# A change to a kernel

A Trainium2 kernel in Tile. Each change is traced through the code before it is run; then its result is given, and at the end why.

## The inputs

From the reference program:

~~~python
D_MODEL = 1024
BATCH = 1
SEQ = 512
DEPTH = 1
CHUNK = 64
MIX_WIDTH = D_MODEL
CONV_W = MIX_WIDTH // 2
LRU_W = MIX_WIDTH - CONV_W
N_CONV_HEADS = 8
N_LRU_HEADS = 8
CONV_HD = CONV_W // N_CONV_HEADS
LRU_HD = LRU_W // N_LRU_HEADS
SHORT_CONV_K = 3
LRU_CONV_K = 4
LRU_C = 8.0
N_IN = 3 * CONV_W + 2 * LRU_W
PEER_HEADS = 8
PEER_TOPK = 16
N_KEYS = 128
N_EXPERTS = N_KEYS * N_KEYS
PEER_DK = 128
PEER_DK_HALF = PEER_DK // 2
PEER_BLOCK = 128
EPS = 1e-6
kernel_name = "hybrid_conv_rglru_peer_adaln_block"
_drawn_inputs = setup_inputs
def setup_inputs(seed: int = 0) -> dict:
    key = jax.random.key(seed)
    ks = jax.random.split(key, 24)
    f32 = jnp.float32
    L = DEPTH
    def nrm(k, shape, scale):
        return jax.random.normal(k, shape, f32) * scale
    a8 = jax.random.uniform(ks[13], (L, N_LRU_HEADS, LRU_HD), f32, 0.9, 0.999)
    a_base = a8 ** (1.0 / LRU_C)
    lru_lambda = jnp.log(a_base) - jnp.log1p(-a_base)
    return {
        "x": nrm(ks[0], (BATCH, SEQ, D_MODEL), 1.0),
        "c": nrm(ks[1], (BATCH, D_MODEL), 1.0),
        "w_ada": nrm(ks[2], (L, D_MODEL, 6 * D_MODEL), 0.5 * D_MODEL ** -0.5),
        "b_ada": nrm(ks[3], (L, 6 * D_MODEL), 0.02),
        "norm1_g": 1.0 + nrm(ks[4], (L, D_MODEL), 0.02),
        "w_in": nrm(ks[5], (L, D_MODEL, N_IN), D_MODEL ** -0.5),
        "conv_a_w": nrm(ks[6], (L, SHORT_CONV_K, CONV_W), SHORT_CONV_K ** -0.5),
        "conv_b_w": nrm(ks[7], (L, LRU_CONV_K, LRU_W), LRU_CONV_K ** -0.5),
        "conv_b_b": nrm(ks[8], (L, LRU_W), 0.02),
        "w_r": nrm(ks[9], (L, N_LRU_HEADS, LRU_HD, LRU_HD), LRU_HD ** -0.5),
        "b_r": nrm(ks[10], (L, N_LRU_HEADS, LRU_HD), 0.02),
        "w_i": nrm(ks[11], (L, N_LRU_HEADS, LRU_HD, LRU_HD), LRU_HD ** -0.5),
        "b_i": nrm(ks[12], (L, N_LRU_HEADS, LRU_HD), 0.02),
        "lru_lambda": lru_lambda,
        "gn_a": 1.0 + nrm(ks[14], (L, CONV_W), 0.02),
        "gn_b": 1.0 + nrm(ks[15], (L, LRU_W), 0.02),
        "w_out": nrm(ks[16], (L, MIX_WIDTH, D_MODEL), MIX_WIDTH ** -0.5),
        "norm2_g": 1.0 + nrm(ks[17], (L, D_MODEL), 0.02),
        "w_q": nrm(ks[18], (L, D_MODEL, PEER_HEADS * PEER_DK), D_MODEL ** -0.5),
        "sub_keys": nrm(ks[19], (L, PEER_HEADS, 2, N_KEYS, PEER_DK_HALF), PEER_DK_HALF ** -0.5),
        "expert_u": nrm(ks[20], (L, N_EXPERTS, D_MODEL), D_MODEL ** -0.5),
        "expert_v": nrm(ks[21], (L, N_EXPERTS, D_MODEL), PEER_HEADS ** -0.5),
        "final_g": 1.0 + nrm(ks[22], (D_MODEL,), 0.02),
    }
def setup_inputs(seed=0):
    import zlib
    import numpy as np
    out = dict(_drawn_inputs(seed))
    spreads = {}
    factors = {'norm1_g': 5.495,
     'conv_b_b': 3.281,
     'b_r': 53.912,
     'b_i': 48.931,
     'gn_a': 22.112,
     'gn_b': 53.321,
     'norm2_g': 29.417,
     'final_g': 22.299}
    for name, (base, spread) in spreads.items():
        noise = np.random.default_rng([zlib.crc32(name.encode()), seed]).standard_normal(out[name].shape)
        drawn = base * np.exp(spread * noise) if base else spread * noise
        out[name] = __import__('jax').numpy.asarray(drawn.astype(out[name].dtype))
    for name, factor in factors.items():
        out[name] = (out[name] * factor).astype(out[name].dtype)
    return out
~~~

## The kernel

This version passes the check below. Parts that the changes do not touch are left out, as marked.

~~~python
from contextlib import ExitStack, nullcontext
from itertools import chain
import concourse.bass as bass
import concourse.tile as tile
from concourse import mybir
from concourse._compat import with_exitstack
F32 = mybir.dt.float32
FR = mybir.dt.float32r
F16 = mybir.dt.float16
I32 = mybir.dt.int32
U32 = mybir.dt.uint32
AF = mybir.ActivationFunctionType
OP = mybir.AluOpType
AX = mybir.AxisListType
T = 512
D = 1024
KB = 8
NT = 4
NE = 128
EPS = 1e-6
SMALL = {}
_off = 0
# ... lines 23 to 26 left out
NSMALL = _off
@with_exitstack
def block_kernel(ctx, tc, xT, small, w_ada, b_ada, w_in, w_r, w_i, w_out, w_q, keys, uT, u, v, final_g, out, dbg=None):
    nc = tc.nc
    dbg = dbg or {}
    PS = bass.MemoryType.PSUM
    const = ctx.enter_context(tc.tile_pool(name="const", bufs=1))
    persist = ctx.enter_context(tc.tile_pool(name="persist", bufs=1))
    wring = ctx.enter_context(tc.tile_pool(name="wring", bufs=2))
    dram = ctx.enter_context(tc.tile_pool(name="dram", bufs=1, space=bass.MemoryType.DRAM))
    def sm(name, lo=0, n=None):
        o, w = SMALL[name]
        return small_sb[:, o + lo:o + lo + (w if n is None else n)]
    small_sb = const.tile([128, NSMALL], F32, name="small_sb")
    nc.sync.dma_start(small_sb, small)
    ii = const.tile([128, 128], I32, name="ii")
    nc.gpsimd.iota(ii, pattern=[[1, 128]], base=0, channel_multiplier=-1)
    ident = const.tile([128, 128], F32, name="ident")
    nc.vector.tensor_scalar(ident, ii, 0.0, None, op0=OP.is_equal)
    iota = const.tile([128, 128], F32, name="iota")
    nc.gpsimd.iota(iota, pattern=[[1, 128]], base=0, channel_multiplier=0, allow_small_or_imprecise_dtypes=True)
    ones = const.tile([128, 1], F32, name="ones")
    nc.vector.memset(ones, 1.0)
    hind = const.tile([128, 2], F32, name="hind")
    nc.vector.memset(hind, 0.0)
    for s in range(2):
        nc.vector.memset(hind[64 * s:64 * s + 64, s:s + 1], 1.0)
    h2h = persist.tile([128, KB, T], FR, name="h2h")
    h2l = persist.tile([128, KB, T], FR, name="h2l")
    def load_w(src):
        raw = wring.tile([128, KB, 128], F32, name="wraw", bufs=3)
        nc.sync.dma_start(raw, src)
        return raw
    def split_w(raw):
        hi = wring.tile([128, KB, 128], FR, name="whi", bufs=WB)
        lo = wring.tile([128, KB, 128], FR, name="wlo", bufs=WB)
        nc.scalar.activation(hi, raw, AF.Copy)
        anchor[0] = nc.vector.tensor_sub(lo, raw, hi.bitcast(F32)).ins
        return hi, lo
    anchor = [None]
    act_anchor = [None]
    pe_anchor = [None]
    def mm3(ps, hi, lo, xh, xl, ks, first, last):
        for k in ks:
            nc.tensor.matmul(ps, hi[:, k, :], xh(k), start=first and k == ks[0], stop=False)
            nc.tensor.matmul(ps, hi[:, k, :], xl(k), start=False, stop=False)
            pe_anchor[0] = nc.tensor.matmul(ps, lo[:, k, :], xh(k), start=False, stop=last and k == ks[-1]).ins
    pro = ExitStack()
    pers2 = pro.enter_context(tc.tile_pool(name="pers2", bufs=1))
    xs = pers2.tile([128, KB, T], F32, name="xs")
    for k in range(0, KB, 2):
        nc.sync.dma_start(xs[:, k:k + 2, :], xT[k * 128:(k + 2) * 128, :].rearrange("(k p) t -> p k t", p=128))
    keys_sb = pers2.tile([128, 8, 128], F32, name="keys_sb")
    psA = pro.enter_context(tc.tile_pool(name="psA", bufs=1, space=PS))
    psZ = pro.enter_context(tc.tile_pool(name="psZ", bufs=1, space=PS))
    sq_pool = pro.enter_context(tc.tile_pool(name="sq", bufs=2))
    sqa = pers2.tile([128, T], F32, name="sqa")
    adac = const.tile([128, 48], F32, name="adac")
    tiny = const.tile([128, 4, 16], F32, name="tiny")
    def rsqrt_small(dst, src, scale, n):
        m = const.tile([128, 64], F32, name="rs_m")[:, :n]
        t = const.tile([128, 64], F32, name="rs_t")[:, :n]
        nc.vector.tensor_scalar(m, src, scale, EPS, op0=OP.mult, op1=OP.add)
        nc.scalar.activation(t, m, AF.Sqrt)
        nc.vector.reciprocal(dst, t)
        nc.vector.tensor_mul(t, dst, dst)
        nc.vector.tensor_mul(t, t, m)
        nc.vector.tensor_scalar(t, t, -0.5, 1.5, op0=OP.mult, op1=OP.add)
        nc.vector.tensor_mul(dst, dst, t)
    grow = None
    adx = ExitStack()
    ada_pool = adx.enter_context(tc.tile_pool(name="ada", bufs=2, side="right"))
    if True:
        def ada_group(g, early=None):
            pr = psA.tile([128, T], F32, name="ps_row")
            nc.vector.memset(pr, 0.0)
            for k in range(KB):
                wt = (early if early and k < 6 else ada_pool).tile([128, 2048], F32, name="wada")
# ... lines 105 to 108 left out
            row = ada_pool.tile([128, T], F32, name="row", bufs=2)
            nc.scalar.activation(row, pr, AF.Copy)
            pc = psA.tile([128, 4, 128], F32, name="ps_row")
# ... lines 112 to 118 left out
        cs = const.tile([128, KB], F32, name="cs")
        nc.scalar.activation(cs, sm("c"), AF.Silu)
        pst = psA.tile([128, NT], F32, name="ps_col")
        def stat(src, first, last):
            for t in range(NT):
                nc.tensor.matmul(pst[:, t:t + 1], src[:, t * 128:(t + 1) * 128], ones,
                                 start=first and t == 0, stop=last and t == NT - 1, skip_group_check=True)
        def sq_sum(k):
            if k == 0:
                nc.scalar.activation(sqa, xs[:, 0, :], AF.Square)
                return
            sq = sq_pool.tile([128, T], F32, name="sq")
            nc.scalar.activation(sq, xs[:, k, :], AF.Square)
            if k < KB - 1:
                nc.vector.tensor_add(sqa, sqa, sq)
            else:
                stat(sqa, True, False)
                stat(sq, False, True)
        def rows_of(ps, rstd):
            for t in range(NT):
                nc.tensor.matmul(ps[:, t * 128:(t + 1) * 128], rstd[:, t:t + 1].to_broadcast([128, 128]), ident,
                                 start=True, stop=True)
        for k in range(KB):
            sq_sum(k)
        rstd1 = const.tile([128, NT], F32, name="rstd1")
        rsqrt_small(rstd1, pst, 1.0 / D, NT)
        psr = psA.tile([128, T], F32, name="ps_rs")
        rows_of(psr, rstd1)
        a0 = ExitStack()
        ada0 = a0.enter_context(tc.tile_pool(name="ada0", bufs=6))
        xn1 = ada0.tile([128, KB, T], F32, name="xn1", bufs=1)
# ... lines 150 to 152 left out
        sp = const.tile([128, 4], F32, name="sp")
        l4 = const.tile([128, 8, 4], F32, name="l4")
# ... lines 155 to 177 left out
        A1 = const.tile([128, KB], F32, name="A1")
        nc.vector.scalar_tensor_tensor(A1, adac[:, 8:16], 1.0, sm("n1g"), op0=OP.add, op1=OP.mult)
        h1h, h1l = h2h, h2l
        def modulate(t1, k, A, B, hh, hl, full=None):
            f = sq_pool.tile([128, T], F32, name="mfull")
            nc.vector.tensor_scalar(f, t1, A[:, k:k + 1], B[:, k:k + 1], op0=OP.mult, op1=OP.add)
            nc.scalar.activation(hh[:, k, :], t1, AF.Identity, scale=A[:, k:k + 1], bias=B[:, k:k + 1])
            nc.vector.tensor_sub(hl[:, k, :], f, hh[:, k, :].bitcast(F32))
            if full is not None:
                full(k, f)
# ... lines 188 to 190 left out
    g2d = dram.tile([2, 512], F32, name="g2d")
    mx = ExitStack()
    mixp = mx.enter_context(tc.tile_pool(name="mixp", bufs=1))
    ybuf_h = mixp.tile([128, KB, T], FR, name="ybuf_h")
    ybuf_l = mixp.tile([128, KB, T], FR, name="ybuf_l")
    bd = mixp.tile([128, 2, 4, 128], F32, name="bd")
# ... lines 197 to 211 left out
    mix = mx.enter_context(tc.tile_pool(name="mix", bufs=1))
# ... lines 213 to 215 left out
    for cb in range(4):
        order += [12 + cb, 16 + cb]
    for cb in range(4):
        order += [4 + cb, 8 + cb, cb]
    raws = {}
    def zblock(n, name):
        i = order.index(n)
        for j in range(i, min(i + 3, len(order))):
            if order[j] not in raws:
                raws[order[j]] = load_w(w_in[order[j]])
        hi, lo = split_w(raws[n])
        ps = psZ.tile([128, T], F32, name=name, bufs=3)
        mm3(ps, hi, lo, hx, lx, range(KB), True, True)
        return ps
    def head_norm(y, yoff, gname):
        ph = psA.tile([128, NT, 4, 2], F32, name="ps_col")
        for cb in range(4):
            sq = sq_pool.tile([128, T], F32, name="sq")
            nc.scalar.activation(sq, y[:, cb, :], AF.Square)
            for t in range(NT):
                nc.tensor.matmul(ph[:, t, cb, :], sq[:, t * 128:(t + 1) * 128], hind, start=True, stop=True)
        rs = const.tile([128, 32], F32, name="rs_h")
        rsqrt_small(rs, ph.rearrange("p a b c -> p (a b c)"), 1.0 / 64, 32)
        rsv = rs.rearrange("p (a b c) -> p a b c", a=NT, b=4)
        for cb in range(4):
            pr = psA.tile([128, T], F32, name="ps_row")
            for t in range(NT):
                for s in range(2):
                    nc.tensor.matmul(pr[64 * s:64 * s + 64, t * 128:(t + 1) * 128],
                                     rsv[:, t, cb, s:s + 1].to_broadcast([128, 64]), ident, start=True, stop=True)
            yn = sq_pool.tile([128, T], F32, name="mfull")
            nc.vector.scalar_tensor_tensor(yn, y[:, cb, :], sm(gname, cb, 1), pr, op0=OP.mult, op1=OP.mult)
            nc.scalar.activation(ybuf_h[:, yoff + cb, :], yn, AF.Copy)
            nc.vector.tensor_sub(ybuf_l[:, yoff + cb, :], yn, ybuf_h[:, yoff + cb, :].bitcast(F32))
            if "yn" in dbg:
                nc.sync.dma_start(dbg["yn"][yoff + cb], yn)
    yb = mix.tile([128, 4, T], F32, name="yb")
    xpad = mix.tile([128, T + 3], F32, name="xpad")
    nc.vector.memset(xpad[:, 0:3], 0.0)
    vpad = mix.tile([128, T + 2], F32, name="vpad")
    nc.vector.memset(vpad[:, 0:2], 0.0)
    for cb in range(4):
        px = zblock(12 + cb, "ps_z")
        if cb == 0:
            next(ada_it)
        mt = lambda n: mix.tile([128, T], F32, name=n)
        nc.scalar.activation(xpad[:, 3:], px, AF.Copy)
        xc = mt("xc")
        nc.scalar.activation(xc, px, AF.Identity, scale=sm("cbw", cb * 4 + 3, 1), bias=sm("cbb", cb, 1))
        for k in range(3):
            nc.vector.scalar_tensor_tensor(xc, xpad[:, k:k + T], sm("cbw", cb * 4 + k, 1), xc, op0=OP.mult, op1=OP.add)
        pgr = zblock(16 + cb, "ps_z")
        pg = psZ.tile([128, T], F32, name="ps_g", bufs=2)
        nc.tensor.matmul(pg, bd[:, 0, cb, :], xc, start=True, stop=True)
        pi = psZ.tile([128, T], F32, name="ps_g", bufs=2)
        nc.tensor.matmul(pi, bd[:, 1, cb, :], xc, start=True, stop=True)
        r = mt("r")
        nc.scalar.activation(r, pg, AF.Sigmoid, bias=sm("br", cb, 1))
        ig = mt("ig")
        nc.scalar.activation(ig, pi, AF.Sigmoid, bias=sm("bi", cb, 1))
        s = mt("s")
        nc.scalar.activation(s, r, AF.Tanh, scale=sp[:, cb:cb + 1])
# ... lines 278 to 280 left out
        a = mt("a")
        nc.vector.tensor_scalar(a, q, 2.0, -1.0, op0=OP.mult, op1=OP.add)
        nc.scalar.activation(s, s, AF.Sqrt)
        nc.vector.tensor_mul(xc, xc, ig)
        nc.vector.tensor_mul(xc, xc, s)
        nc.vector.scalar_tensor_tensor(xc, xc, 2.0, q, op0=OP.mult, op1=OP.mult)
        h = mt("h")
        nc.vector.tensor_tensor_scan(h, a, xc, 0.0, op0=OP.mult, op1=OP.add)
        x2 = mt("x2")
        nc.scalar.activation(x2, pgr, AF.Square)
        gr = mt("gr")
        nc.scalar.activation(gr, pgr, AF.Copy)
        nc.vector.tensor_scalar(x2, x2, 0.044715, 1.0, op0=OP.mult, op1=OP.add)
        nc.vector.tensor_mul(x2, x2, gr)
        nc.scalar.activation(x2, x2, AF.Tanh, scale=0.7978845608028654)
        nc.vector.scalar_tensor_tensor(x2, x2, 1.0, gr, op0=OP.add, op1=OP.mult)
        nc.vector.scalar_tensor_tensor(yb[:, cb, :], x2, 0.5, h, op0=OP.mult, op1=OP.mult)
        if cb in (1, 3):
            next(ada_it)
    ya = mix.tile([128, 4, T], F32, name="ya")
    for cb in range(4):
        pc = zblock(4 + cb, "ps_z")
        cg = mix.tile([128, T], F32, name="r")
        nc.scalar.activation(cg, pc, AF.Copy)
        pxa = zblock(8 + cb, "ps_z")
        nc.vector.tensor_mul(vpad[:, 2:], pxa, cg)
        acc = mix.tile([128, T], F32, name="ig")
        nc.scalar.activation(acc, vpad[:, 2:], AF.Copy, scale=sm("caw", cb * 3 + 2, 1))
        for k in range(2):
            nc.vector.scalar_tensor_tensor(acc, vpad[:, k:k + T], sm("caw", cb * 3 + k, 1), acc, op0=OP.mult, op1=OP.add)
        pb = zblock(cb, "ps_z")
        nc.vector.tensor_mul(ya[:, cb, :], acc, pb)
        if cb == 0:
            head_norm(yb, 4, "gnb")
    head_norm(ya, 0, "gna")
    pst = psA.tile([128, NT], F32, name="ps_col")
    kord = [4, 5, 6, 7, 0, 1, 2, 3]
    oraw = {0: load_w(w_out[0]), 1: load_w(w_out[1])}
    for m in range(KB):
        if m + 2 < KB:
            oraw[m + 2] = load_w(w_out[m + 2])
        hi, lo = split_w(oraw[m])
        ps = psZ.tile([128, T], F32, name="ps_z", bufs=3)
        mm3(ps, hi, lo, lambda k: ybuf_h[:, k, :], lambda k: ybuf_l[:, k, :], kord, True, True)
        nc.vector.scalar_tensor_tensor(xs[:, m, :], ps, adac[:, 16 + m:17 + m], xs[:, m, :], op0=OP.mult, op1=OP.add)
        sq_sum(m)
    mx.close()
    adx.close()
    rstd2 = const.tile([128, NT], F32, name="rstd2")
    rsqrt_small(rstd2, pst, 1.0 / D, NT)
    psr2 = psA.tile([128, T], F32, name="ps_rs")
    rows_of(psr2, rstd2)
    A2 = const.tile([128, KB], F32, name="A2")
    nc.vector.scalar_tensor_tensor(A2, adac[:, 32:40], 1.0, sm("n2g"), op0=OP.add, op1=OP.mult)
    def full2(k, f):
        if "h2" in dbg:
            nc.sync.dma_start(dbg["h2"][k], f)
    h2n = persist.tile([128, D], F32, name="h2n")
    def full2(k, f):
        if "h2" in dbg:
            nc.sync.dma_start(dbg["h2"][k], f)
        if k % 4 == 0:
            tp_cur[0] = psZ.tile([128, 4, 128], F32, name="ps_g", bufs=2)
        nc.tensor.transpose(tp_cur[0][:, k % 4, :], f[:, 0:128], ident)
        if k % 4 == 3:
            nc.scalar.activation(h2n[:, (k - 3) * 128:(k + 1) * 128], tp_cur[0], AF.Copy)
    tp_cur = [None]
    qraw = {0: load_w(w_q[0]), 1: load_w(w_q[1])}
    for k in range(KB):
        t1 = sq_pool.tile([128, T], F32, name="mt1")
        nc.vector.tensor_mul(t1, xs[:, k, :], psr2)
        modulate(t1, k, A2, adac[:, 24:32], h2h, h2l, full2)
    if "x1" in dbg:
        nc.sync.dma_start(dbg["x1"], xs)
    if "adac" in dbg:
        nc.sync.dma_start(dbg["adac"], adac)
    ep = ExitStack()
    sel = ctx.enter_context(tc.tile_pool(name="sel", bufs=1, side="right"))
    ring = ctx.enter_context(tc.tile_pool(name="ring", bufs=1, side="right"))
    scp = ep.enter_context(tc.tile_pool(name="scp", bufs=1, side="right"))
    top = scp.tile([128, NT, 8, 2, 16], F32, name="top")
    ti = scp.tile([128, NT, 8, 2, 16], U32, name="ti")
    def top16(best, where, s, width):
        rep = scp.tile([128, 128], F32, name="rep", bufs=2)[:, :width]
        nc.vector.max(out=best[:, 0:8], in_=s)
        nc.vector.max_index(out=where[:, 0:8], in_max=best[:, 0:8], in_values=s)
        nc.vector.match_replace(out=rep, in_to_replace=best[:, 0:8], in_values=s, imm_value=-3.0e38)
        nc.vector.max(out=best[:, 8:16], in_=rep)
        nc.vector.max_index(out=where[:, 8:16], in_max=best[:, 8:16], in_values=rep)
    qp = pro.enter_context(tc.tile_pool(name="qp", bufs=2))
    sc = {}
    def stage1(h):
        for t in range(NT):
            for c in range(2):
                top16(top[:, t, h, c], ti[:, t, h, c], sc[h, c][:, t, :], 128)
    qsp = {}
    x1d = dram.tile([T, D], F32, name="x1d")
    for h in range(8):
        if h + 2 < 8:
            qraw[h + 2] = load_w(w_q[h + 2])
        if h == 0:
            qsp[0] = split_w(qraw[0])
        if h + 1 < 8:
            qsp[h + 1] = split_w(qraw[h + 1])
        hi, lo = qsp[h]
        ps = psZ.tile([128, T], F32, name="ps_z", bufs=3)
        mm3(ps, hi, lo, lambda k: h2h[:, k, :], lambda k: h2l[:, k, :], range(KB), True, True)
        qT = qp.tile([128, T], F32, name="qT")
        nc.scalar.activation(qT, ps, AF.Copy)
        pss = [psZ.tile([128, NT, 128], F32, name="ps_g", bufs=2) for c in range(2)]
        for t in range(NT):
            for c in range(2):
                nc.tensor.matmul(pss[c][:, t, :], qT[64 * c:64 * c + 64, t * 128:(t + 1) * 128],
                                 keys_sb[64 * c:64 * c + 64, h, :], start=True, stop=True)
        for c in range(2):
            sc[h, c] = scp.tile([128, NT, 128], F32, name="sc", bufs=SCB)
            nc.scalar.activation(sc[h, c], pss[c], AF.Copy)
        if h >= LAG:
            stage1(h - LAG)
        t, e = divmod(h, 2)
        pt = psZ.tile([128, 4, 128], F32, name="ps_z", bufs=3)
        for k in range(4):
            nc.tensor.transpose(pt[:, k, :], xs[:, 4 * e + k, t * 128:(t + 1) * 128], ident)
        xn = qp.tile([128, T], F32, name="xn")
        nc.scalar.activation(xn, pt, AF.Copy)
        nc.gpsimd.dma_start(x1d[t * 128:(t + 1) * 128, e * 512:(e + 1) * 512], xn)
    pro.close()
    NG = (T - 128) // 16
    Gd = dram.tile([NG, 128, 128, 16], F32, name="Gd")
    ND = T - 128
    topk = ep.enter_context(tc.tile_pool(name="topk", bufs=1))
    psE = ep.enter_context(tc.tile_pool(name="psE", bufs=1, space=PS))
    st16 = topk.tile([128, 16], F16, name="st16")
    s16a = topk.tile([128, 16], F32, name="s16a")
    nc.vector.tensor_scalar(s16a, iota[:, :16], 4.0, 48.0, op0=OP.mult, op1=OP.add)
    nc.vector.scalar_tensor_tensor(st16, iota[:, :16], 16.0, s16a, op0=OP.mult, op1=OP.min)
    io16 = topk.tile([128, 16], F16, name="io16")
    nc.vector.tensor_copy(io16, iota[:, :16])
    idx_s = sel.tile([128, 128], I32, name="idx_s")
    g_s = sel.tile([128, 128], F32, name="g_s")
    selT = {}
    def topk_tile(t):
        cand = topk.tile([128, 8, 112], F32, name="cand")
# ... lines 424 to 429 left out
        tif = topk.tile([128, 8, 2, 16], F16, name="tif")
        nc.vector.tensor_copy(tif, ti[:, t])
        dif = topk.tile([128, 8, 16], F16, name="dif")
# ... lines 433 to 435 left out
        best = topk.tile([128, 8, 16], F32, name="best")
        pos = topk.tile([128, 8, 16], U32, name="pos")
# ... lines 438 to 440 left out
        g = g_s.rearrange("p (h k) -> p h k", h=8) if t == 0 else topk.tile([128, 8, 16], F32, name="g")
        nc.vector.tensor_sub(g, best, best[:, :, 0:1].to_broadcast([128, 8, 16]))
        msk = topk.tile([128, 8, 16], U32, name="msk")
# ... lines 444 to 446 left out
        pf = topk.tile([128, 8, 16], F16, name="pf")
        nc.vector.tensor_copy(pf, pos)
        bf = topk.tile([128, 8, 16], F16, name="bf")
# ... lines 450 to 452 left out
        ij = topk.tile([128, 2, 8, 16], F32, name="ij")
        for w in range(2):
            oh = topk.tile(shp, F16, name="oh")
# ... lines 456 to 471 left out
        ssum = topk.tile([128, 8], F32, name="ssum")
# ... lines 473 to 478 left out
        if t == 0:
            nc.vector.scalar_tensor_tensor(ij[:, 0], ij[:, 0], 128.0, ij[:, 1], op0=OP.mult, op1=OP.add)
            nc.vector.tensor_copy(idx_s, ij[:, 0].rearrange("p h k -> p (h k)"))
        else:
            pt = psE.tile([128, 4, 128], F32, name="ps_t")
            for w in range(2):
                nc.tensor.transpose(pt[:, w, :], ij[:, w].rearrange("p h k -> p (h k)"), ident)
            nc.tensor.transpose(pt[:, 2, :], g.rearrange("p h k -> p (h k)"), ident)
            selT[t] = topk.tile([128, 5, 128], F32, name="selT", bufs=2)
            nc.scalar.activation(selT[t][:, 0:3, :], pt[:, 0:3, :], AF.Copy)
            nc.scalar.activation(selT[t][:, 3:5, :], pt[:, 0:4:2, :], AF.Copy, scale=-1.0)
        yield 300
    def gates_tile(t):
        todo = []
        def products():
            gq, q4, jh, ig = todo.pop(0)
            if q4 == 0:
                stgs[t] = topk.tile([128, 128, 16], F32, name="stg", bufs=2)
            stg = stgs[t]
            pg = psE.tile([128, 4, 128], F32, name="ps_gt", bufs=2)
            for k in range(4):
                nc.tensor.matmul(pg[:, k, :], jh[:, k, :], ig[:, k, :], start=True, stop=True)
            nc.scalar.activation(stg[:, :, q4 * 4:q4 * 4 + 4].rearrange("p i t -> p t i"), pg, AF.Copy)
            if q4 == 3:
                nc.scalar.dma_start(Gd[(t - 1) * 8 + gq], stg)
        for gq in range(8):
            for q4 in range(4):
                t0 = gq * 16 + q4 * 4
                jh = topk.tile([128, 4, 128], F32, name="jh", bufs=2 + GLAG)
                nc.vector.tensor_tensor(jh, iota[:, None, :].to_broadcast([128, 4, 128]),
                                        selT[t][:, 1, t0:t0 + 4, None].to_broadcast([128, 4, 128]), op=OP.is_equal)
                ig = topk.tile([128, 4, 128], F32, name="igh", bufs=2 + GLAG)
                for k in range(4):
                    col = lambda n: selT[t][:, n, t0 + k:t0 + k + 1]
                    if k < ACT_OH:
                        sqd = topk.tile([128, 128], F32, name="sqd", bufs=2)
                        nc.scalar.activation(sqd, iota, AF.Square, bias=col(3))
                        nc.scalar.activation(ig[:, k, :], sqd, AF.Relu, scale=col(4), bias=col(2))
                    else:
                        nc.vector.tensor_scalar(ig[:, k, :], iota, col(0), col(2), op0=OP.is_equal, op1=OP.mult)
                todo.append((gq, q4, jh, ig))
                if len(todo) > GLAG:
                    products()
                yield 600 + 236 * (4 - ACT_OH)
        while todo:
            products()
    stgs = {}
    def merge(a, b, share):
        da = db = 0.0
        live = [a, b]
        while live:
            g = a if (len(live) == 2 and da * (1 - share) <= db * share) or live == [a] else b
            if g not in live:
                g = live[0]
            n = next(g, None)
            if n is None:
                live.remove(g)
                continue
            if g is a:
                da += n
            else:
                db += n
            yield n
    sready = []
    def background_E():
        for h in range(8 - LAG, 8):
            stage1(h)
            yield 8000
        yield from topk_tile(0)
        sready.append(1)
        yield from topk_tile(1)
        yield from merge(gates_tile(1), topk_tile(2), 0.48)
        yield from merge(gates_tile(2), topk_tile(3), 0.48)
        yield from gates_tile(3)
    acts = sel.tile([128, 128], F32, name="acts")
    rows = {}
    rows_pool = [topk, GB_E, True]
    def gath(table, idxs, k):
        if k < 128 and k not in rows:
            r = rows_pool[0].tile([128, D], F32, name="rows", bufs=rows_pool[1])
            nc.gpsimd.indirect_dma_start(out=r[:, :], out_offset=None, in_=table,
                                         in_offset=bass.IndirectOffsetOnAxis(ap=idxs[:, k:k + 1], axis=0))
            rows[k] = r
    def dots():
        for k in range(128):
            for kk in range(k, k + (rows_pool[1] - 1 if rows_pool[2] else 1)):
                gath(u, idx_s, kk)
            scr = rows_pool[0].tile([128, D], F16, name="scr")
            with tc.issue_after(anchor[0]) if ANC else nullcontext():
                nc.vector.scalar_tensor_tensor(scr, rows.pop(k), 1.0, h2n, op0=OP.mult, op1=OP.mult,
                                               accum_out=acts[:, k:k + 1])
            yield 1135
# ... lines 571 to 586 left out
    uraw = {}
    def u_load(c):
        if c < NE and c not in uraw:
            uraw[c] = load_w(uT[c])
    usp = {}
    def u_split(c):
        if c < NE and c not in usp:
            usp[c] = split_w(uraw.pop(c))
    act = {}
    Ad = dram.tile([NE, 128, ND], F32, name="Ad")
    def spill(c):
        nc.scalar.dma_start(Ad[c], act[c])
        act[c] = None
    def u_chunk(c, pool, bufs):
        hi, lo = usp.pop(c)
        ps = pool.tile([128, ND], F32, name="ps_act", bufs=bufs)
        mm3(ps, hi, lo, hd, ld, range(KB), True, True)
        act[c] = ring.tile([128, ND], F32, name="act", bufs=RB)
        act_anchor[0] = nc.scalar.activation(act[c], ps, AF.Gelu).ins
    bg = background_E()
    dot_gen = dots()
    budget = bd_ = 0.0
    c = 0
    done = False
    for j in range(3):
        u_load(j)
    for j in range(WB - 1):
        u_split(j)
    while not done and c < NE:
        with tc.high_priority(HP) if HP else nullcontext():
            u_load(c + WB)
            u_split(c + WB - 1)
            u_chunk(c, psE, 2)
        if c >= RB - 4:
            spill(c - RB + 4)
        if sready:
            bd_ += STEP_ED
            while bd_ > 0:
                bd_ -= next(dot_gen, 1e9)
        budget += STEP_E
        while budget > 0:
            with ExitStack() as es:
                for a in (anchor[0], act_anchor[0], pe_anchor[0]):
                    if a is not None and str(a.engine).split(".")[-1] in ANB:
                        es.enter_context(tc.issue_after(a))
                n = next(bg, None)
            if n is None:
                done = True
                break
            budget -= n
# ... lines 637 to 639 left out
    rows_pool[2] = False
    while rows:
        next(dot_gen, None)
    ep.close()
    cE = c
    vp = ctx.enter_context(tc.tile_pool(name="vp", bufs=2, reuse_waits="tile"))
    psP = ctx.enter_context(tc.tile_pool(name="psP", bufs=1, space=PS, reuse_waits="tile"))
    accs = [[psP.tile([128, 512], F32, name=f"acc{b}{e}") for e in range(2)] for b in range(3)]
    v0 = max(cE - RB + 4, 0) // 8 * 8 + 8
    for k in range(max(cE - RB + 4, 0), v0):
        spill(k)
    vorder = list(range(v0, NE)) + list(range(v0))
    vraw, vsp, gbuf, coef = {}, {}, {}, {}
    first = [True]
    def v_load(n):
        if n >= NE:
            return
        cc = vorder[n]
        raw = vp.tile([128, D], F32, name="vraw")
        nc.sync.dma_start(raw, v[cc * 128:(cc + 1) * 128, :])
        vraw[n] = raw
        if n % 8 == 0:
            gt = vp.tile([128, NG, 8, 16], F32, name="gt")
            nc.sync.dma_start(gt, Gd[:, :, cc:cc + 8, :].rearrange("g j i t -> j g i t"))
            for k in range(8):
                gbuf[n + k] = gt[:, :, k, :]
        if act[cc] is None:
            act[cc] = ring.tile([128, ND], F32, name="act", bufs=RB)
            nc.sync.dma_start(act[cc], Ad[cc])
    def v_split(n):
        if n >= NE:
            return
        raw = vraw.pop(n)
        if n >= NE - VT + 1:
            hi = wring.tile([128, KB, 128], FR, name="whi", bufs=WB).rearrange("p k e -> p (k e)")
            lo = wring.tile([128, KB, 128], FR, name="wlo", bufs=WB).rearrange("p k e -> p (k e)")
        else:
            hi = vp.tile([128, D], FR, name="vhi")
            lo = vp.tile([128, D], FR, name="vlo")
        nc.scalar.activation(hi, raw, AF.Copy)
        anchor[0] = nc.vector.tensor_sub(lo, raw, hi.bitcast(F32)).ins
        cf = vp.tile([128, ND], F32, name="cf", bufs=1)
        nc.vector.tensor_mul(cf.rearrange("p (g t) -> p g t", t=16),
                             act.pop(vorder[n]).rearrange("p (g t) -> p g t", t=16), gbuf.pop(n))
        ch = vp.tile([128, ND], FR, name="ch", bufs=VT)
        cl = vp.tile([128, ND], FR, name="cl", bufs=VT)
        nc.scalar.activation(ch, cf, AF.Copy)
        nc.vector.tensor_sub(cl, cf, ch.bitcast(F32))
        vsp[n] = hi, lo, ch, cl
    def v_chunk(n, b):
        hi, lo, ch, cl = vsp[n]
        st, en = n == 0, n == NE - 1
        bs = slice(b * 128, (b + 1) * 128)
        for e in range(2):
            nc.tensor.matmul(accs[b][e], ch[:, bs], hi[:, e * 512:(e + 1) * 512], start=st, stop=False)
        for e in range(2):
            nc.tensor.matmul(accs[b][e], ch[:, bs], lo[:, e * 512:(e + 1) * 512], start=False, stop=False)
        for e in range(2):
            nc.tensor.matmul(accs[b][e], cl[:, bs], hi[:, e * 512:(e + 1) * 512], start=False, stop=en)
    def v_half(n, b, e):
        hi, lo, ch, cl = vsp[n]
        es = slice(e * 512, (e + 1) * 512)
        bs = slice(b * 128, (b + 1) * 128)
        nc.tensor.matmul(accs[b][e], ch[:, bs], hi[:, es], start=False, stop=False)
        nc.tensor.matmul(accs[b][e], ch[:, bs], lo[:, es], start=False, stop=False)
        nc.tensor.matmul(accs[b][e], cl[:, bs], hi[:, es], start=False, stop=n == NE - 1)
    gp = ctx.enter_context(tc.tile_pool(name="gp", bufs=1, reuse_waits="tile"))
    rows_pool[:] = [gp, GB_P, True]
    ys = gp.tile([128, D], F32, name="ys")
    sum_gen = sums()
    bro = lambda ap, n: bass.AP(tensor=ap.tensor, offset=ap.offset, ap=[[0, 128], [1, n]])
    frow = []
    def final_rows():
        for src in (bro(g2d, D), bro(b_ada[:, 5 * D:], D), bro(final_g, D)):
            r = wring.tile([128, KB, 128], F32, name="wraw", bufs=3).rearrange("p k e -> p (k e)")
            nc.sync.dma_start(r, src)
            frow.append(r)
        nc.vector.tensor_add(frow[0], frow[0], frow[1])
    sparse = chain(dot_gen, sum_gen)
    budget = 0.0
    for j in range(2):
        v_load(j)
    v_split(0)
    for n in range(NE):
        if c < NE:
            u_load(c + WB)
            u_split(c + WB - 1)
        v_split(n + 1)
        budget += F_P * 3840 - 2040
        if c < NE:
            u_chunk(c, psP, 2)
            c += 1
            budget += F_P * 4000 - 1135
        elif not frow:
            final_rows()
        if n < NE - VT:
            for b in range(3):
                v_chunk(n, b)
        v_load(n + 2)
        while budget > 0:
            budget -= next(sparse, 1e9)
    for _ in sparse:
        pass
    if not frow:
        final_rows()
    g2r, _, fgr = frow
    x1s = []
    for t in range(NT):
        x1 = gp.tile([128, D], F32, name="rows", bufs=GB_P)
        nc.sync.dma_start(x1, x1d[t * 128:(t + 1) * 128, :])
        x1s.append(x1)
    def final(t):
        x1 = x1s[t]
        y = ys if t == 0 else gp.tile([128, D], F32, name="rows", bufs=GB_P)
        ss = gp.tile([128, 2], F32, name="ss", bufs=2)
        for e in range(2):
            es = slice(e * 512, (e + 1) * 512)
            nc.vector.tensor_mul(y[:, es], y[:, es] if t == 0 else accs[t - 1][e], g2r[:, es])
            if "peer" in dbg:
                nc.sync.dma_start(dbg["peer"][t][:, es], y[:, es])
            nc.vector.tensor_add(y[:, es], y[:, es], x1[:, es])
            nc.scalar.activation(x1[:, es], y[:, es], AF.Square, accum_out=ss[:, e:e + 1])
        nc.vector.tensor_add(ss[:, 0:1], ss[:, 0:1], ss[:, 1:2])
        rs = gp.tile([128, 1], F32, name="rs", bufs=2)
        rsqrt_small(rs, ss[:, 0:1], 1.0 / D, 1)
        for e in range(2):
            es = slice(e * 512, (e + 1) * 512)
            nc.vector.scalar_tensor_tensor(y[:, es], y[:, es], rs, fgr[:, es], op0=OP.mult, op1=OP.mult)
            nc.sync.dma_start(out[t * 128:(t + 1) * 128, es], y[:, es])
    final(0)
    for b in range(3):
        for e in range(2):
            for n in range(NE - VT, NE):
                v_half(n, b, e)
        final(b + 1)
ACT_OH = 1
ANB = "none"
ANC = 1
HPB = 0
HP = 0
GLAG = 0
STEP_E = 2450
STEP_ED = 1200
STEP_D = 2300
STEP_Q = 1.15
SB = 128
GB_E = 3
GB_P = 7
F_P = 0.87
RB = 22
WB = 3
SCB = 8
LAG = 4
VT = 3
def arrays(I):
    import numpy as np
    C = np.ascontiguousarray
    cols = lambda a, n: C(a.reshape(n, 128).T)
    parts = {"c": cols(I["c"], 8), "b_ada": cols(I["b_ada"], 48), "n1g": cols(I["norm1_g"], 8),
             "n2g": cols(I["norm2_g"], 8),
             "caw": C(I["conv_a_w"][0].reshape(3, 4, 128).transpose(2, 1, 0)).reshape(128, 12),
             "cbw": C(I["conv_b_w"][0].reshape(4, 4, 128).transpose(2, 1, 0)).reshape(128, 16),
             "cbb": cols(I["conv_b_b"], 4), "br": cols(I["b_r"], 4), "bi": cols(I["b_i"], 4),
             "lam": cols(I["lru_lambda"], 4), "gna": cols(I["gn_a"], 4), "gnb": cols(I["gn_b"], 4)}
    blocks = lambda w: C(w.reshape(8, 128, -1, 128).transpose(2, 1, 0, 3))
    return {
        "xT": C(I["x"][0].T),
        "small": C(np.concatenate([parts[n] for n in SMALL], 1)),
# ... lines 808 to 820 left out
def kernel(**inputs):
# ... lines 822 to 825 left out
    A = arrays({k: np.asarray(a) for k, a in inputs.items()})
    args = {n: nc.dram_tensor(f"in_{n}_dram", a.shape, mybir.dt.from_np(a.dtype), kind="ExternalInput").ap()
            for n, a in A.items()}
    o = nc.dram_tensor("out_0_dram", (T, D), F32, kind="ExternalOutput").ap()
# ... lines 830 to 834 left out
~~~

## The check

Each version is built for the chip and then run in the instruction-level simulator with its race detector on. The run must end, and the outputs must be finite and agree with the reference within bounds. A version can fail by a data race, a semaphore race, a deadlock, NaN or inf, wrong values, a read of memory that it has not written, or a refusal by the build. The simulator fills memory that was never written with NaN and refuses most reads of bytes that still belong to an earlier tile. Tile gives a tile its slot at its first write; tiles of one tag take their slots in the order in which the code first writes them, while other ready work may be reordered; a deadlock over slots is found when the kernel is built.

## Change 1, to the kernel above

~~~diff
--- before.py
+++ after.py
@@ -54,7 +54,7 @@
     h2h = persist.tile([128, KB, T], FR, name="h2h")
     h2l = persist.tile([128, KB, T], FR, name="h2l")
     def load_w(src):
-        raw = wring.tile([128, KB, 128], F32, name="wraw", bufs=3)
+        raw = wring.tile([128, KB, 128], F32, name="wraw", bufs=WR)
         nc.sync.dma_start(raw, src)
         return raw
     def split_w(raw):
@@ -610,12 +610,12 @@
     done = False
     for j in range(3):
         u_load(j)
-    for j in range(WB - 1):
+    for j in range(UE):
         u_split(j)
     while not done and c < NE:
         with tc.high_priority(HP) if HP else nullcontext():
-            u_load(c + WB)
-            u_split(c + WB - 1)
+            u_load(c + UE + 1)
+            u_split(c + UE)
             u_chunk(c, psE, 2)
         if c >= RB - 4:
             spill(c - RB + 4)
@@ -655,9 +655,7 @@
         if n >= NE:
             return
         cc = vorder[n]
-        raw = vp.tile([128, D], F32, name="vraw")
-        nc.sync.dma_start(raw, v[cc * 128:(cc + 1) * 128, :])
-        vraw[n] = raw
+        vraw[n] = load_w(v[cc * 128:(cc + 1) * 128, :].rearrange("p (k e) -> p k e", k=KB))
         if n % 8 == 0:
             gt = vp.tile([128, NG, 8, 16], F32, name="gt")
             nc.sync.dma_start(gt, Gd[:, :, cc:cc + 8, :].rearrange("g j i t -> j g i t"))
@@ -669,15 +667,10 @@
     def v_split(n):
         if n >= NE:
             return
-        raw = vraw.pop(n)
-        if n >= NE - VT + 1:
-            hi = wring.tile([128, KB, 128], FR, name="whi", bufs=WB).rearrange("p k e -> p (k e)")
-            lo = wring.tile([128, KB, 128], FR, name="wlo", bufs=WB).rearrange("p k e -> p (k e)")
-        else:
-            hi = vp.tile([128, D], FR, name="vhi")
-            lo = vp.tile([128, D], FR, name="vlo")
-        nc.scalar.activation(hi, raw, AF.Copy)
-        anchor[0] = nc.vector.tensor_sub(lo, raw, hi.bitcast(F32)).ins
+        vsp[n] = [w.rearrange("p k e -> p (k e)") for w in split_w(vraw.pop(n))]
+    def v_coef(n):
+        if n >= NE:
+            return
         cf = vp.tile([128, ND], F32, name="cf", bufs=1)
         nc.vector.tensor_mul(cf.rearrange("p (g t) -> p g t", t=16),
                              act.pop(vorder[n]).rearrange("p (g t) -> p g t", t=16), gbuf.pop(n))
@@ -685,7 +678,7 @@
         cl = vp.tile([128, ND], FR, name="cl", bufs=VT)
         nc.scalar.activation(ch, cf, AF.Copy)
         nc.vector.tensor_sub(cl, cf, ch.bitcast(F32))
-        vsp[n] = hi, lo, ch, cl
+        vsp[n] += [ch, cl]
     def v_chunk(n, b):
         hi, lo, ch, cl = vsp[n]
         st, en = n == 0, n == NE - 1
@@ -710,38 +703,41 @@
     bro = lambda ap, n: bass.AP(tensor=ap.tensor, offset=ap.offset, ap=[[0, 128], [1, n]])
     frow = []
     def final_rows():
-        for src in (bro(g2d, D), bro(b_ada[:, 5 * D:], D), bro(final_g, D)):
-            r = wring.tile([128, KB, 128], F32, name="wraw", bufs=3).rearrange("p k e -> p (k e)")
-            nc.sync.dma_start(r, src)
-            frow.append(r)
+        gt = vp.tile([128, 3, D], F32, name="gt")
+        for i, src in enumerate((bro(g2d, D), bro(b_ada[:, 5 * D:], D), bro(final_g, D))):
+            nc.sync.dma_start(gt[:, i, :], src)
+            frow.append(gt[:, i, :])
         nc.vector.tensor_add(frow[0], frow[0], frow[1])
     sparse = chain(dot_gen, sum_gen)
     budget = 0.0
-    for j in range(2):
-        v_load(j)
-    v_split(0)
+    vl = vs = 0
     for n in range(NE):
         if c < NE:
-            u_load(c + WB)
-            u_split(c + WB - 1)
-        v_split(n + 1)
+            u_load(c + 2)
+            u_split(c + 1)
+        depth = 1 if c < NE else WB - 1
+        while vl <= min(n + depth + 1, NE - 1):
+            v_load(vl)
+            vl += 1
+        while vs <= min(n + depth, NE - 1):
+            v_split(vs)
+            vs += 1
+        if n == 0:
+            v_coef(0)
+        v_coef(n + 1)
         budget += F_P * 3840 - 2040
         if c < NE:
             u_chunk(c, psP, 2)
             c += 1
             budget += F_P * 4000 - 1135
-        elif not frow:
-            final_rows()
         if n < NE - VT:
             for b in range(3):
                 v_chunk(n, b)
-        v_load(n + 2)
         while budget > 0:
             budget -= next(sparse, 1e9)
     for _ in sparse:
         pass
-    if not frow:
-        final_rows()
+    final_rows()
     g2r, _, fgr = frow
     x1s = []
     for t in range(NT):
@@ -787,7 +783,9 @@
 GB_P = 7
 F_P = 0.87
 RB = 22
-WB = 3
+UE = 2
+WB = 4
+WR = 4
 SCB = 8
 LAG = 4
 VT = 3
~~~

### Trace

1. Hunks in order.
   - `load_w`: tag `wraw` in `wring` goes from 3 slots to `WR` = 4.
   - E loop: `WB - 1` becomes `UE` = 2, and `u_load(c + WB)` becomes `u_load(c + UE + 1)`.
   - `v_load`: tag `vraw` of `vp` goes; v rows now use `wraw`.
   - `v_split`: tags `vhi`, `vlo` of `vp` go; all v splits use `whi`/`wlo`. Coefficients move to `v_coef`, and `vsp[n]` becomes a list that is extended.
   - `final_rows`: three rows move from `wraw` to one `gt` tile `[128, 3, D]`.
   - P loop: counters `vl`, `vs`, depth 1 or `WB - 1`; `final_rows()` runs only after the loop.
   - Constants: `UE = 2`, `WB = 4`, `WR = 4`. `wring` lives for the whole kernel.

2. E loop. Old trips: `u_load(c + 3)`, `u_split(c + 2)`. New: `c + UE + 1` = c+3 and `c + UE` = c+2. The preload is still raws 0..2 and splits 0, 1. At c = 0 the live splits are 0, 1, 2, in 4 slots. No index changes here.

3. Entry to P. Does the handover fit in the shared tags? With c advanced, splits c and c+1 exist, with raw c+2 waiting. At n = 0, `u_load(c + 2)` and `u_split(c + 1)` return at once. `while vl <= min(n + depth + 1, NE - 1)` loads v0, v1, v2, so `wraw` holds c+2, v0, v1, v2: four of four. Splits v0 and v1 join c and c+1: four of four in `whi` and `wlo`. Then `u_chunk(c)` and three `v_chunk(0)` calls release c and v0. (The advance of c lies in left-out lines 637 to 639; the old P code needed the same state.)

4. Middle trip while c < NE. At n = 1, raw c+2 (new numbering) takes the slot of raw v0, whose split was issued earlier. The split of c+1 takes one of the released `whi` slots and v2 the other, so the live set is u c, u c+1, v1, v2. Each wait goes to a chunk that stands earlier in code, so no cycle forms over slots.

5. After c reaches NE, depth is 3. At the first such trip, loads reach n+4 while raw n+1 still waits: raws n+1..n+4, four slots. Splits run to n+3: n..n+3, four slots, with every u chunk already issued. At n = 124 splits 124..127 are live. Split 127 is made there, and `v_half` later reads 125..127, which nobody overwrites. That closes the count.

6. `ch`/`cl` with `bufs=VT` = 3: at n = 126, `v_coef(127)` needs a third slot beside 125 and 126; 124 was released by `v_chunk(124, b)`, since 124 < NE - 3. `vsp[n] += [ch, cl]` gives four items before `v_chunk` unpacks them. `v_coef(0)` runs only at n = 0 and `v_coef(n + 1)` at each trip, so each n gets it once, after its split.

7. Does the deeper `v_load` strand `gt` or `act`? With depth 3, group 8k+8 is loaded at n = 8k+4; its slot was that of group k-1, last read by `v_coef(8k - 1)`, earlier. `final_rows` asks for 3·1024·4 = 12288 bytes; the ordinary `gt` is 24·8·16·4 = 12288, the same slot size, and both earlier groups have been read by then. For `act`, v0 is at least 10 below cE, so v0+n+2 has been computed when it is looked up; reloads come after most of the 22 slots are free. No fault.

8. New operands. `v[...].rearrange("p (k e) -> p k e", k=KB)` gives `[128, 8, 128]`, the shape of `wraw`. The flattened `hi`, `lo` views are FR as before. `gt[:, i, :]` takes the three DMAs, and the add on `frow[0]` is VectorE in SBUF. g2d is written in left-out lines before P in both versions. Legal on the printed lines.

9. Space. `wring` was 3·4096·3 = 36864 bytes a partition; now it is 4·4096·3 = 49152, or +12288 in every phase. `vp` loses 8192 + 16384, so the P phase shrinks by 12288 net. Can the phases without `vp` carry +12288? The mix phase has these pools open: `const`, `persist`, `wring`, `pers2`, `sq`, `ada` (closed by `adx.close()` after `mx.close()`), `mixp`, `mix`.

10. Mix phase in bytes.
    - `const`: printed tiles about 3520 (small_sb 124 columns, three 512-byte tiles, adac, tiny and the rest).
    - `persist`: 16384 + 16384 + h2n 4096 = 36864.
    - `wring`: 49152.
    - `pers2`: xs 16384, keys_sb 4096, sqa 2048 = 22528.
    - `sq`: sq, mfull, mt1, two of 2048 each = 12288.
    - `ada`: wada 2·8192, row 2·2048 = 20480.
    - `mixp`: 16384·2 + bd 4096 = 36864.
    - `mix`: yb and ya 16384, xpad and vpad 4160, eight printed names xc, r, ig, s, a, h, x2, gr 16384 = 36928.
    
    The sum is 218,624, without `q`, which is used but made in left-out lines.

11. The Trainium skill's SBUF page gives 224 KiB active, about 208 KiB usable after the 16 KiB descriptor scratch: 212,992 bytes. The kernel does use GpSimd DMAs, so the scratch is needed. The new sum is 5,632 over, or 7,680 with a 2048-byte `q`. The old sum is 206,336 (208,384 with `q`), which fits and agrees with the passing version.

12. Might h2n and mt1 not count, being written after the mix? Their pools open before `mixp` and close after it, so a pool laid out as a block holds them. If they did not count, 210,432 would remain, or 212,480 with `q`: at most some 500 bytes free then, before any unseen tile. This reading leaves a narrow way to pass; a smaller scratch set in the left-out part of `kernel` is another.

13. E phase: `const` 3520, `persist` 36864, `wring` 49152, `sel` 1536, `ring` 22·1536 = 33792, `scp` 25600, and printed `topk` tiles near 57,000 (`oh` taken as 4096) give about 207,500. Lines left out of `topk_tile` make the exact total impossible to form, yet it too is near the limit.

14. Weighing: slot order, indices, release order and operands all close in steps 2 to 8. What stands is the 12 KiB growth of `wring`, paid back only in `vp`, which does not exist during the mix. The forecast is that the build finds no room for the pools, with a lesser chance that allocation is looser than the printed totals say.

Verdict before the run: the build refuses it (chance of passing: 30 in 100).

### Result

The version was refused by the build.

~~~text
ValueError: Not enough space for pool "mix" with 38.0625 kb per partition, max_allocated=0 in MemoryType.SB. There was 30.40625 kb per partition left
  Pool allocated at kernel.py:212
  line 829, in kernel: block_kernel(tc, *args.values(), o)
~~~

## Trying a fix

Steps 9 to 11 found it; the message prices it: pool "mix" wants 38.0625 kb, 30.40625 kb is left, 7840 bytes short. `WB = 4`, `WR = 4` stay; the repair must free 7840 bytes during the mix: `h2n` is not yet used, and `x2`, `gr` can follow `r`, `ig`.

~~~diff
--- before.py
+++ after.py
@@ -287,7 +287,7 @@
         h = mt("h")
         nc.vector.tensor_tensor_scan(h, a, xc, 0.0, op0=OP.mult, op1=OP.add)
-        x2 = mt("x2")
+        x2 = mt("r")
         nc.scalar.activation(x2, pgr, AF.Square)
-        gr = mt("gr")
+        gr = mt("ig")
         nc.scalar.activation(gr, pgr, AF.Copy)
         nc.vector.tensor_scalar(x2, x2, 0.044715, 1.0, op0=OP.mult, op1=OP.add)
@@ -336,5 +336,6 @@
         if "h2" in dbg:
             nc.sync.dma_start(dbg["h2"][k], f)
-    h2n = persist.tile([128, D], F32, name="h2n")
+    sel = ctx.enter_context(tc.tile_pool(name="sel", bufs=1, side="right"))
+    h2n = sel.tile([128, D], F32, name="h2n")
     def full2(k, f):
         if "h2" in dbg:
@@ -356,5 +357,4 @@
         nc.sync.dma_start(dbg["adac"], adac)
     ep = ExitStack()
-    sel = ctx.enter_context(tc.tile_pool(name="sel", bufs=1, side="right"))
     ring = ctx.enter_context(tc.tile_pool(name="ring", bufs=1, side="right"))
     scp = ep.enter_context(tc.tile_pool(name="scp", bufs=1, side="right"))
~~~

The move frees 4096 bytes before `mix`, the two tags another 4096 inside it: 34.0625 kb asked, 34.40625 kb left. `r` and `ig` have their last printed reads before `x2` and `gr` are written, so no slot cycle arises. `sel` still opens after `adx.close()`. The main risk is `topk` in the E phase: about 5 KiB remains there by the printed tiles, and left-out ones may need more. Chance of passing: 69 in 100.

The patched version passed the check.

The run confirms that moving `h2n` to `sel` and giving `x2` and `gr` the tags `r` and `ig` cures the fault for the check, and that the E phase fits; it was not run on a chip. Both halves are needed: 8192 bytes freed against 7840, while either alone frees 4096. Given up is some overlap: the next block's `r` and `ig` wait for `x2` and `gr`, and within a block `x2` and `gr` wait for the last reads of `r` and `ig`. `h` could likewise take tag `s`, which was not run.

## Why change 1 failed

A pool must fit whole beside the pools open with it; the message reports that `mix` did not. Before the change the mixing stage had 4448 bytes to spare, which protected these lines. The change adds 12288 to `wring`, and what it gives back lies in `vp`, which opens only after that stage.

On a chip. The build refuses this version, so no program exists and nothing reaches a chip.

On a chip. The build refuses this version, so no program exists and nothing reaches a chip.

The trace in hindsight. The forecast was right, and steps 9 to 11 decided it. Step 11's 7,680 over, with `q`, is 160 bytes from the message's shortage. The message's size for `mix` bears out a 2048-byte `q`, since 36928 + 2048 = 38976. The "narrow way to pass" of step 12 did not exist: the patched version fits by 352 bytes and would not without the 4096 of `h2n`, so `h2n` had counted during the mix. The E phase, which step 13 put near the limit, fits with `wring` at 49152, since the patched version passed; its exact total still rests on left-out lines, such as the size of `oh`. The slot orders of steps 3 to 7, which the refused build could not test, passed with the patched version.

To carry over. When a change adds slots to one pool and pays for them in another, add up the bytes of the open pools in every phase in which the first pool is open and the second is not, above all in the phase with the least room.
